# A change to a kernel

A Trainium2 kernel in raw Bass. Each change is traced through the code before it is run; then its result is given, and at the end why.

## The inputs

From the reference program:

~~~python
D_MODEL = 1024
BATCH = 1
SEQ = 256
DEPTH = 2
N_MIXERS = 2
N_SSM_LAYERS = (DEPTH + 1) // 2
N_ATTN_LAYERS = DEPTH // 2
SSM_WIDTH = D_MODEL
SSM_GROUP = 16
SSM_GROUPS = SSM_WIDTH // SSM_GROUP
SSM_STATE = 64
DT_MIN = 1e-3
DT_MAX = 1e-1
HEAD_DIM = 128
N_HEADS = D_MODEL // HEAD_DIM
ATTN_WIDTH = N_HEADS * HEAD_DIM
ROT_DIM = HEAD_DIM // 4
ROPE_THETA = 500000.0
MOBA_BLOCK = 256
MOBA_TOPK = 3
Q_CHUNK = 128
NORM_EPS = 1e-6
MLA_HEADS = 8
MLA_NOPE = 64
MLA_ROPE = 32
MLA_V = 64
MLA_Q_RANK = 256
MLA_KV_RANK = 128
Q_BLOCK = 128
CONV_CH = 512
CONV_WIDTH = 31
RET_HEADS = 4
RET_DK = 128
RET_DV = 256
RET_CHUNK = 128
FFN_HIDDEN = -(-8 * D_MODEL // (3 * 256)) * 256
N_BRANCH = 3
ROPE_BASE = 10000.0
EPS = 1e-6
IN_SPLITS = (MLA_Q_RANK, MLA_KV_RANK, MLA_ROPE, 2 * CONV_CH,
             RET_HEADS * RET_DK, RET_HEADS * RET_DK, RET_HEADS * RET_DV, RET_HEADS * RET_DV,
             N_BRANCH * D_MODEL)
_drawn_inputs = setup_inputs
def setup_inputs(seed=0):
    out = dict(first_inputs(seed))
    for name, value in second_inputs(seed + 1).items():
        if name != "x":
            out[name + "_2"] = value
    return out
def setup_inputs(seed=0):
    import zlib
    import numpy as np
    out = dict(_drawn_inputs(seed))
    spreads = {}
    factors = {'norm_g': 3.538,
     'ssm_a_re': 43.493,
     'ssm_b_glu': 8.0,
     'attn_q_gain': 8.0,
     'attn_k_gain': 8.0,
     'ln_ffn_post_2': 16.783,
     'mla_q_norm_2': 21.819,
     'mla_kv_norm_2': 8.0,
     'conv_ln_g_2': 22.512,
     'conv_ln_b_2': 23.856,
     'ret_gn_g_2': 27.552,
     'ln_mix_post_2': 8.0,
     'ln_ffn_pre_2': 3.658,
     'conv_b_dw_2': 8.0,
     'ret_decay_logits_2': 29.72}
    for name, (base, spread) in spreads.items():
        noise = np.random.default_rng([zlib.crc32(name.encode()), seed]).standard_normal(out[name].shape)
        drawn = base * np.exp(spread * noise) if base else spread * noise
        out[name] = __import__('jax').numpy.asarray(drawn.astype(out[name].dtype))
    for name, factor in factors.items():
        out[name] = (out[name] * factor).astype(out[name].dtype)
    return out
~~~

## The kernel

This version passes the check below. Parts that the changes do not touch are left out, as marked.

~~~python
import math
from contextlib import ExitStack
import numpy as np
import concourse.bass as bass
from concourse import mybir
F32 = mybir.dt.float32
F32R = mybir.dt.float32r
I32 = mybir.dt.int32
ALU = mybir.AluOpType
ACT = mybir.ActivationFunctionType
AX = mybir.AxisListType.X
P = 128
SEQ = 256
TT = SEQ // P
D = 1024
DT = D // P
# ... lines 17 to 37 left out
FCH = 256
# ... lines 39 to 82 left out
    half = dim // 2
# ... lines 84 to 86 left out
C_ID, C_MASK = 0, 128
# ... lines 88 to 96 left out
NORMS = ["hn", "h1"] + [f"L{l}.{n}" for l in range(DEPTH2) for n in ("h", "h2")]
# ... lines 98 to 126 left out
def build(nc, stream, consts, x_in, ssm_ab, ssm_ldt, ssm_bc, rows, qk_gain, positions, decay, conv_p, lat_gain, out):
# ... lines 128 to 142 left out
    with ctx:
        def sb(name, shape, dt=F32, scope=None):
            return (scope or ctx).enter_context(nc.sbuf_tensor(name, shape, dt))
        def sem(name):
            return ctx.enter_context(nc.semaphore(name))
# ... lines 148 to 170 left out
        before = [max((m for m in range(n) if place[m] == place[n]), default=None) for n in range(NS)]
# ... lines 172 to 182 left out
        ident = const[:, C_ID:C_ID + P]
        xT = sb("x_T", [P, TT, D])
        hT = sb("h_T", [P, TT, D])
# ... lines 186 to 198 left out
        f_hi = sb("act_F_hi", [P, DT, SEQ], F32R)
        f_lo = sb("act_F_lo", [P, DT, SEQ], F32R)
# ... lines 201 to 295 left out
        turned_bank = [ctx.enter_context(nc.psum_tensor(f"turned{i}", [P, 512], F32)) for i in range(2)]
        mixed_bank = [ctx.enter_context(nc.psum_tensor(f"mixed{i}", [P, 512], F32)) for i in range(2)]
# ... lines 298 to 320 left out
        turned = sem("turned_ready")
        turned_hi = sem("turned_hi_made")
        turned_lo = sem("turned_lo_made")
        mixed = sem("mixed_ready")
        dt_exp = sem("dt_exp")
        norm_sums = sem("norm_sums")
        norm_roots = sem("norm_roots")
        rows_normed = sem("rows_normed")
        ssm_rates = sem("ssm_rates")
        ssm_mag = sem("ssm_mag")
        decay_abs = sem("decay_abs")
        decay_exp = sem("decay_exp")
        angles = sem("angles")
        sines = sem("sines")
# ... lines 335 to 404 left out
        ret_g_gained = sem("ret_g_gained")
# ... lines 406 to 414 left out
        mix_scaled = sem("mix_scaled")
# ... lines 416 to 435 left out
        mix_at, turn_at = {}, {}
        no_high = []
        def highs(n):
            return n + 1 - sum(m <= n for m in no_high)
# ... lines 440 to 450 left out
        def reader_of(name, t):
            l, kind, i = split_name(name)
            n = 2 * i + t + 1
            return {
# ... lines 455 to 464 left out
                "mla_o.": (mla_weighed, 4 * l + n), "conv_o.": (conv_weighed, 4 * l + n),
                "ret_o.": (ret_weighed, 4 * l + n),
                "out.": (mix_scaled, 4 * l + n), "down.": (ffn_scaled, 4 * l + n),
# ... lines 468 to 477 stand in the diff
        def gain_row(eng, name):
            n = gain_no[name]
            eng.wait_ge(gain_in[n % 2], 16 * (n // 2))
# ... lines 481 to 490 left out
        def bank_of(eng, name, t):
            c = table[name]
            if t == 0 and name in tiled:
                eng.wait_ge(first_tile, tiled[name])
# ... lines 495 to 503 stand in the diff
        def conv_part(b):
            return conv_F[:, 2 * b:2 * b + 2, PAD:PAD + SEQ]
        def glu_part(i, t):
# ... lines 507 to 509 left out
        def _(pe):
# ... lines 511 to 513 left out
            def whole_slot(s, par, first, last, tiles=range(TT)):
                pe.wait_ge(raw_in[place[pos]], landed(pos))
                w = s["width"]
                for t in tiles:
# ... lines 518 to 520 left out
                    for kk in range(s["nk"]):
                        k = s["k"] + kk
                        i = pe.matmul(acc[par][t][:, 0:w], f0[:, k, t * P:(t + 1) * P], whole(pos, slice(kk * w, (kk + 1) * w)),
                                      start=first and kk == 0, stop=last and kk == s["nk"] - 1)
                return i
            def wait_turned(n):
                if n > DT // 2:
                    pe.wait_ge(turned_lo, n - DT // 2)
                else:
                    pe.wait_ge(turned_hi, n)
# ... lines 531 to 597 left out
            def by_tile(n, before):
                nonlocal pos
                a = pos
                for t in range(TT):
                    for j in range(n):
                        pos = a + j if t else a
                        for step in before.get((t, j), ()):
                            step()
                        name = slots[a + j]["chunk"]
                        i = tile_slot(a + j, t)
                        if t == TT - 1:
                            i.then_inc(slot_used, 1)
                        elif name in tiled and a + j == table[name]["end"] - 1:
                            i.then_inc(first_tile, 1)
                for j in range(n):
                    name = slots[a + j]["chunk"]
                    acc_user[table[name]["par"]] = name
                pos = a + n
            def turn_tile(name, t, half, src, ready):
                n = len(turn_at)
                turn_at[f"{name}.{t}.{half}"] = (n, pos)
                if n >= 2:
                    wait_turned(n - 1)
                pe.wait_ge(*ready(t, half))
# ... lines 622 to 629 stand in the diff
                if mix_user[n % 2]:
                    pe.wait_ge(mix_user[n % 2][0], mix_user[n % 2][1])
                mix_user[n % 2] = (who, value)
                return mixed_bank[n % 2]
            def turn(name, ktiles, src, ready, feeds=False, behind=1, begin=0):
                start = len(turn_at)
# ... lines 636 to 642 left out
                for k in range(begin, ktiles, 2):
                    n = len(turn_at)
                    turn_at[f"{name}.{k // 2}"] = (n, pos)
                    if n >= 2:
                        wait_turned(n - 1)
                    for t in range(TT):
                        who, value = ready(t, k)
# ... lines 650 to 652 left out
                    i.then_inc(turned, 1)
# ... lines 654 to 657 left out
            def split_made():
                wait_turned(len(turn_at))
            def tiles_of(tensor):
                return lambda t, k: tensor[:, t, k * P:(k + 1) * P]
            pe.wait_ge(consts_in, 16)
            pe.wait_ge(col_rows_in, 32)
            pe.transpose(mixed_bank[0][:, 0:2 * DT], col_rows[:, :], const[0:2 * DT, C_ID:C_ID + 2 * DT]).then_inc(cols_turned, 1)
# ... lines 665 to 677 left out
            def taps(qd):
# ... lines 679 to 690 left out
                i.then_inc(mixed, 1)
                turned_b(qd, 0)
            def turned_b(qd, n):
# ... lines 694 to 697 left out
                i.then_inc(mixed, 1)
            def turned_taps_and_b(qd):
# ... lines 700 to 703 left out
                i.then_inc(mixed, 1)
                for n in range(1, 4):
                    turned_b(qd, n)
            def turned_u(qd):
# ... lines 708 to 711 left out
                i.then_inc(mixed, 1)
# ... lines 713 to 752 left out
            def turned_y(part):
                for t in range(TT):
                    pe.wait_ge(y_landed[part], 16 * TT)
# ... lines 756 to 760 left out
                i.then_inc(mixed, 1)
            def glu_slot(part):
                pe.wait_ge(y_lo_made, part + 1)
# ... lines 764 to 806 left out
            turned_y(3)
            glu_slot(2)
            def turner(name, src, ready):
# ... lines 810 to 824 stand in the diff
                    h, done = i - 1, base + i
                    if i < n_heads:
                        pe.wait_ge(*roped(i))
                        b = mix(f"{tag}.qk{i}", qk_copied, done + 1)
                        for n, src in enumerate((src_q, src_k)):
                            for t in range(TT):
                                x = pe.transpose(b[0:dk, (2 * n + t) * P:(2 * n + t + 1) * P], src(t, i), ident)
                        x.then_inc(mixed, 1)
                    gap()
                    if i > 0:
                        pe.wait_ge(probs_scaled, 2 * done)
                        b = mix(f"{tag}.pt{h}", probs_T_copied, done)
                        for qt in range(TT):
                            for kt in range(qt + 1 if masked else TT):
                                n = kt + qt if masked else 2 * kt + qt
                                x = pe.transpose(b[:, n * P:(n + 1) * P], probs[:, h % 2, qt, kt * P:(kt + 1) * P], ident)
                        x.then_inc(mixed, 1)
                    if i < n_heads:
                        pe.wait_ge(qk_copied, done + 1)
# ... lines 844 to 848 left out
                        x.then_inc(mixed, 1)
                    for step in ahead[0:1] if i == n_heads else ():
                        step()
                    gap()
                    for step in ahead[1:2] if i == n_heads else ():
                        step()
                    if i > 0 and (masked or h % 2):
                        pe.wait_ge(probs_T_copied, done)
# ... lines 857 to 861 left out
            def attn_product(h, probs):
                pe.wait_ge(v_copied, 2 * (h // 4) + 2)
                b = mix(f"attn.o{h}", *((outs_copied, h + 1) if h < HEADS - 2 else (attn_rows, h - HEADS // 2 + 2)))
                pt = a_pt[:, h % 2, :, :, :].rearrange("p a b c -> p (a b c)")
                pe.matmul(b[:, 0:SEQ], vT[:, 0, h * HD:(h + 1) * HD], pt[:, 0:SEQ], start=True, stop=False)
                pe.matmul(b[:, P:SEQ], vT[:, 1, h * HD:(h + 1) * HD], pt[:, SEQ:CAUSAL], start=False, stop=True).then_inc(mixed, 1)
            heads("attn", HEADS, HD, lambda t, h: qT[:, t, h * HD:(h + 1) * HD], lambda t, h: kT[:, t, h * HD:(h + 1) * HD],
# ... lines 869 to 878 stand in the diff
                split_made()
                run(12)
                pe.wait_ge(mla_roped, 2 * TT * (l + 1))
# ... lines 882 to 885 left out
                def mla_product(h, _):
                    n = len(turn_at)
                    turn_at[f"L{l}.mla.pair{h // 2}"] = (n, pos)
                    wait_turned(n - 1)
                    for kt in range(TT):
                        for e in range(2):
                            x = pe.matmul(turned_bank[n % 2][MV * e:MV * (e + 1), 0:SEQ], mv[:, kt, h - 1 + e, :],
                                          m_pt[:, e, kt, :, :].rearrange("p q k -> p (q k)"), start=(kt == 0),
                                          stop=(kt == TT - 1), skip_group_check=True)
                    x.then_inc(turned, 1)
                fillers = [36]
                def turned_ret_qk(h):
# ... lines 898 to 902 left out
                    x.then_inc(mixed, 1)
# ... lines 904 to 910 left out
                for t in range(TT):
# ... lines 912 to 917 left out
                    x.then_inc(turned, 1)
                run(2)
                pe.wait_ge(ret_v_copied, 4 * (l + 1))
                for h in range(RH + 1):
                    if h < RH:
# ... lines 923 to 927 left out
                        x.then_inc(mixed, 1)
                    if h > 0:
# ... lines 930 to 935 left out
                        x.then_inc(mixed, 1)
                wait_turned(turn_at[f"L{l}.cback1"][0] + 1)
                for n in range(2):
# ... lines 939 to 943 left out
                    x.then_inc(mixed, 1)
# ... lines 945 to 947 left out
                def turn_ro(k):
                    fed.append(len(turn_at) + 1)
                    turn(f"L{l}.ro", k + 2, tiles_of(hT), lambda t, k: (ret_rows, 4 * l + 2 * (k // 4) + t + 1), begin=k)
# ... lines 951 to 963 left out
                go, have = turner(f"L{l}.merged", lambda t, k: gates[:, 0, t, k * P:(k + 1) * P],
                                  lambda t, half: (merged, 4 * l + 2 * half + t + 1))
                by_tile(2, {(0, 1): [go(0, 0)], (1, 0): [go(1, 0)], (1, 1): [go(0, 1)]})
# ... lines 967 to 974 stand in the diff
                for kk in range(2):
                    for t in range(TT):
                        x = pe.transpose(b[:, kk * SEQ + t * P:kk * SEQ + (t + 1) * P],
                                         ffn_h[:, 0, t * FCH + kk * P:t * FCH + (kk + 1) * P], ident)
                x.then_inc(mixed, 1)
# ... lines 980 to 984 left out
                by_tile(4, {})
                if l + 1 < DEPTH2:
                    go, have = norm_turner(f"L{l + 1}.h", 4 + 2 * l)
            assert pos == NS, (pos, NS)
        @block.sync
        def _(sp):
# ... lines 991 to 1015 left out
            for s, d in enumerate(slots):
# ... lines 1017 to 1035 left out
                sp.dma_start(whole(s, slice(0, n)), src).then_inc(*loaded(s))
# ... lines 1037 to 1042 left out
        def _(act):
            pos = 0
            def make_hi(s):
# ... lines 1046 to 1051 left out
                act.activation(high(s, slice(0, n)), whole(s, slice(0, n)), ACT.Copy).then_inc(hi_made, 1)
            splits = splitter(make_hi)
            def take(name):
                n, p = mix_at[name]
                splits(p + AHEAD)
                act.wait_ge(mixed, n + 1)
# ... lines 1058 to 1064 left out
            def turn_hi(name, dst, ktiles, scale=1.0, k0=0, begin=0, ahead=AHEAD):
                for k in range(begin, ktiles, 2):
                    n, p = turn_at[f"{name}.{k // 2}"]
                    splits(p + ahead)
                    act.wait_ge(turned, n + 1)
                    nk = min(2, ktiles - k)
                    act.activation(dst[:, k0 + k:k0 + k + nk, :], turned_bank[n % 2][:, 0:nk * SEQ].rearrange("p (k t) -> p k t", t=SEQ),
                                   ACT.Copy, scale=scale).then_inc(turned_hi, 1)
            last_squares = None
            def squares(src, total, done, value, scale=1.0, out=junk):
# ... lines 1075 to 1077 left out
                act.activation(out[:, 0:src.shape[1]], src, ACT.Square, scale=scale, accum_out=total).then_inc(done, 1)
                last_squares = (done, value)
            norms_squared = Count()
            norms_squared.n = TT
            def norm_square(name, t, half, ready, value):
                act.wait_ge(ready, value)
# ... lines 1084 to 1089 stand in the diff
                act.wait_ge(turned, n + 1)
                act.activation(f_hi[:, 4 * half:4 * half + 4, t * P:(t + 1) * P],
                               turned_bank[n % 2][:, :].rearrange("p (k t) -> p k t", t=P),
                               ACT.Copy, scale=scale).then_inc(turned_hi, 1)
            def evac(name, tiles=range(TT)):
                l, kind, i = split_name(name)
                cols = slice(i * 512, (i + 1) * 512)
                odd = slice((i % 2) * 512, (i % 2 + 1) * 512)
# ... lines 1098 to 1100 left out
                for t in tiles:
                    b = bank_of(act, name, t)
                    read, value = who[t][0], who[t][1]
                    if kind == "ssm_in." and i < 2:
                        act.wait_ge(norm_roots, 1)
                        act.activation(uT[:, t, cols], b, ACT.Copy, scale=stats_of("hn", 6)[:, 2 + t:3 + t]).then_inc(read, 1)
# ... lines 1107 to 1117 left out
                    elif kind == "attn_in." and i < 6:
                        act.activation(vT[:, t, odd], b, ACT.Copy).then_inc(read, 1)
                    elif kind == "attn_in.":
                        act.activation(z_heads(i, t), b, ACT.Tanh, scale=0.5).then_inc(attn_z_tanh, 1)
                    elif kind == "lat.":
                        a = stats_of(f"L{l}.lat", 8)
                        act.activation(cT[:, t, :], b, ACT.Copy).then_inc(read, 1)
# ... lines 1125 to 1127 left out
                    elif kind == "glu." and i == 0:
                        act.activation(conv_part(t), b.rearrange("p (k t) -> p k t", t=SEQ), ACT.Copy, scale=0.5).then_inc(read, 1)
                    elif kind == "glu.":
                        act.activation(conv_t[:, t, :], b, ACT.Tanh, scale=0.5).then_inc(read, 1)
                    elif kind == "uq.":
                        act.activation(mq[:, t, 4 * i:4 * i + 4, :], b.rearrange("p (h d) -> p h d", h=4), ACT.Copy).then_inc(read, 1)
                    elif kind == "ukv.":
                        v = b.rearrange("p (h d) -> p h d", h=4)
                        act.activation(mk[:, t, 4 * i:4 * i + 4, 0:NOPE], v[:, :, 0:NOPE], ACT.Copy)
                        act.activation(mv[:, t, 4 * i:4 * i + 4, :], v[:, :, NOPE:NOPE + MV], ACT.Copy).then_inc(read, 1)
                    elif kind == "ret." and i < 4:
                        act.activation(rv[:, t, odd], b, ACT.Copy).then_inc(read, 1)
# ... lines 1140 to 1164 left out
            def gained(k):
                n = turn_at[f"hn.{k // 2}"][0]
                act.wait_ge(turned, n + 1)
# ... lines 1168 to 1170 left out
                x.then_inc(turned_hi, 1)
# ... lines 1172 to 1229 left out
            def order_u(qd):
                act.wait_ge(u_sub_in[qd % 2], 16 * (qd // 2 + 1))
                if qd > 0:
                    act.wait_ge(mixed, mix_at[f"ssm{qd - 1}.u"][0] + 1)
                act.activation(u_by_group[:, :, :, :], u_sub[:, qd % 2, :, :].rearrange("p m (g c) -> p g m c", c=GROUP), ACT.Copy).then_inc(u_ordered, 1)
            def group_u(qd):
# ... lines 1236 to 1238 left out
                act.activation(u_group_F[:, qd % 2, :, :], b[:, :].rearrange("p (g k) -> p g k", k=P), ACT.Copy).then_inc(u_groups_copied, 1)
# ... lines 1240 to 1306 left out
            tile_hi("yg", 1, 1, 0.125, 4)
# ... lines 1308 to 1313 left out
            def normed_tail(name, x_at):
# ... lines 1315 to 1320 left out
                    norm_square(name, 0, 1, x_updated, x_at + 3)
                else:
                    splits(end)
# ... lines 1324 to 1337 stand in the diff
                end = pos + table[f"L{l}.{kind}1"]["n"]
                splits(end + 3)
                evac(f"L{l}.{kind}1", [0])
                splits(end + 4)
                x_at = 8 * l + (kind == "down.") * 4
# ... lines 1343 to 1355 stand in the diff
            def heads(tag, n_heads, dk, qk, probs, probs_t, stt, base, masked, gap, extra, out, ahead=()):
                def keys(t):
                    return slice(0, P) if masked and t == 0 else slice(0, SEQ)
                def divide(h):
                    act.wait_ge(sums_inverted, base + h + 1)
                    for t in range(TT):
                        act.activation(probs[:, h % 2, t, keys(t)], probs[:, h % 2, t, keys(t)], ACT.Copy,
                                       scale=stt[:, h % 2, 4 + t:5 + t]).then_inc(probs_scaled, 1)
                for i in range(n_heads + 1):
                    if i < n_heads:
                        b = take(f"{tag}.qk{i}")
                        act.activation(qk[0:dk, i % 2, :], b[0:dk, :], ACT.Copy).then_inc(qk_copied, 1)
# ... lines 1368 to 1373 left out
                    if i > 0:
                        b = take(f"{tag}.pt{i - 1}")
                        n = CAUSAL if masked else TT * SEQ
                        act.activation(probs_t[:, (i - 1) % 2, :, :, :].rearrange("p a b c -> p (a b c)")[:, 0:n], b[:, 0:n],
                                       ACT.Copy).then_inc(probs_T_copied, 1)
# ... lines 1379 to 1397 left out
            def attn_hi_of(a, n, gated):
                act.wait_ge(attn_rows, gated)
                act.activation(f_hi[:, a:a + n, :], gF[:, a:a + n, :], ACT.Copy, scale=0.5).then_inc(attn_hi, 1)
            def attn_gap(i, half):
                run(1)
            def attn_out(h):
                if h < HEADS - 2:
# ... lines 1405 to 1408 left out
                    act.activation(gF[:, h, :], b[:, 0:SEQ], ACT.Copy).then_inc(outs_copied, 1)
# ... lines 1410 to 1419 left out
            for l in range(DEPTH2):
# ... lines 1421 to 1441 left out
                def mla_out(h):
                    if h % 2:
                        n, p = turn_at[f"L{l}.mla.pair{h // 2}"]
                        splits(p + AHEAD)
                        act.wait_ge(turned, n + 1)
                        act.activation(mo_hi[:, h // 2, :], turned_bank[n % 2][:, 0:SEQ], ACT.Copy).then_inc(turned_hi, 1)
# ... lines 1448 to 1462 left out
                for h in range(RH):
                    b = take(f"L{l}.ro{h}")
                    o = (rqT, rkT)[h // 2][:, :, (h % 2) * RDV:(h % 2 + 1) * RDV]
                    act.activation(o, b[:, :].rearrange("p (t e) -> p t e", t=TT), ACT.Copy).then_inc(ret_o_copied, 1)
# ... lines 1467 to 1484 left out
                act.activation(cf_hi[:, :, :].rearrange("p k t -> p (k t)"), flat, ACT.Copy, scale=0.5).then_inc(conv_hi, 1)
# ... lines 1486 to 1491 left out
                for c in range(HT // 2 + 1):
                    if c < HT // 2:
                        run(4)
                    if c == 1:
                        act.activation(h2_hi[:, 0:2, :].rearrange("p k t -> p (k t)"), take(f"L{l}.f0")[:, :],
                                       ACT.Copy, scale=0.5).then_inc(hid_hi, 1)
                    elif c > 1:
                        act.wait_ge(ffn_hid, FFN_F * l + c - 1)
                        act.activation(h2_hi[:, 2 * c - 2:2 * c, :].rearrange("p k t -> p (k t)"), ffn_h[:, (c - 1) % 2, :],
                                       ACT.Copy, scale=0.5).then_inc(hid_hi, 1)
# ... lines 1502 to 1507 left out
        def _(dve):
            count = Count()
            pos = 0
            def make_lo(s):
# ... lines 1512 to 1515 left out
                dve.tensor_tensor(low(s, slice(0, n)), whole(s, slice(0, n)), high(s, slice(0, n)).bitcast(F32),
                                  ALU.subtract).then_inc(lo_made, 1)
            splits = splitter(make_lo)
            def take(name):
                n, p = mix_at[name]
                splits(p + AHEAD)
                dve.wait_ge(mixed, n + 1)
# ... lines 1523 to 1529 left out
            def turn_lo(name, hi, lo, ktiles, scale=1.0, k0=0, begin=0, ahead=AHEAD):
                for k in range(begin, ktiles, 2):
                    n, p = turn_at[f"{name}.{k // 2}"]
                    splits(p + ahead)
                    dve.wait_ge(turned_hi, highs(n))
                    nk = min(2, ktiles - k)
                    dve.scalar_tensor_tensor(out=lo[:, k0 + k:k0 + k + nk, :].rearrange("p k t -> p (k t)"),
                                             in0=turned_bank[n % 2][:, 0:nk * SEQ], scalar=scale,
                                             in1=hi[:, k0 + k:k0 + k + nk, :].rearrange("p k t -> p (k t)").bitcast(F32),
                                             op0=ALU.mult, op1=ALU.subtract).then_inc(turned_lo, 1)
            def stt(o, a, s, b, op0=ALU.mult, op1=ALU.mult):
                return dve.scalar_tensor_tensor(out=o, in0=a, scalar=s, in1=b, op0=op0, op1=op1)
            def tt(o, a, b, op):
                return dve.tensor_tensor(o, a, b, op)
            def ts(o, a, s1_, s2_, op0, op1=None):
                return dve.tensor_scalar(o, a, s1_, s2_, op0, op1) if op1 else dve.tensor_scalar(o, a, s1_, s2_, op0)
            def cmul(o_r, o_i, a_r, a_i, b_r, b_i, w):
# ... lines 1547 to 1551 left out
                tt(o_r, w[0], w[1], ALU.subtract).then_inc(dve_steps, count())
                tt(o_i, w[2], w[3], ALU.add).then_inc(dve_steps, count())
                dve.wait_ge(dve_steps, count.n)
            def apply_norm(no, gain, t):
# ... lines 1556 to 1563 stand in the diff
                dve.wait_ge(turned_hi, highs(n))
                part = (slice(None), slice(4 * half, 4 * half + 4), slice(t * P, (t + 1) * P))
                stt(f_lo[part], turned_bank[n % 2][:, :].rearrange("p (k t) -> p k t", t=P), scale,
                    f_hi[part].bitcast(F32), ALU.mult, ALU.subtract).then_inc(turned_lo, 1)
            def evac(name, tiles=range(TT)):
                l, kind, i = split_name(name)
                cols = slice(i * 512, (i + 1) * 512)
                odd = slice((i % 2) * 512, (i % 2 + 1) * 512)
# ... lines 1572 to 1590 left out
                for t in tiles:
# ... lines 1592 to 1620 left out
                    elif kind in ("out.", "down."):
                        dve.wait_ge(post_sums, 8 * l + (kind == "down.") * 4 + 2 * i + t + 1)
                        g = gain_row(dve, f"L{l}.mix_post" if kind == "out." else f"L{l}.ffn_post")
                        tt(hT[:, t, cols], b, g[:, cols], ALU.mult).then_inc(read, 1)
                    elif kind == "ffn." and i == 0:
                        part = slice(t * FCH, (t + 1) * FCH)
                        dve.wait_ge(ffn0_tanh, TT * l + t + 1)
                        stt(ffn_t[:, 0, part], ffn_t[:, 0, part], 1.0, b[:, 0:FCH], ALU.add).then_inc(dve_steps, count())
                        dve.wait_ge(dve_steps, count.n)
                        tt(ffn_h[:, 0, part], ffn_t[:, 0, part], b[:, FCH:2 * FCH], ALU.mult).then_inc(read, 1)
# ... lines 1631 to 1641 left out
            def reduced(ang, turns_w, both):
                n = ang.shape[1]
                for c, quarter in enumerate((0.25, 0.0)):
                    ts(turns_w[:, c * n:(c + 1) * n], ang, 1.0 / TWO_PI, quarter, ALU.mult, ALU.add).then_inc(dve_steps, count())
                dve.wait_ge(dve_steps, count.n)
                ts(turns_w, turns_w, ROUND, ROUND, ALU.add, ALU.subtract).then_inc(dve_steps, count())
# ... lines 1648 to 1836 left out
            def y_lo(part):
                b = mixed_bank[mix_at[f"y{part}"][0] % 2]
                dve.wait_ge(y_hi_made, part + 1)
                two = slice(2 * part, 2 * part + 2)
                stt(f_lo[:, two, :].rearrange("p k t -> p (k t)"), b[:, :], 0.5,
                    f_hi[:, two, :].rearrange("p k t -> p (k t)").bitcast(F32), ALU.mult, ALU.subtract).then_inc(y_lo_made, 1)
# ... lines 1843 to 1874 left out
            def y_gated(part):
                dve.wait_ge(y_landed[part], 16 * TT)
                dve.wait_ge(y_hi_made, part + 1)
# ... lines 1878 to 1891 left out
            def glu_bias(i, t):
                tt(glu_part(i, t), bank_of(dve, f"glu.{i}", t), gain_row(dve, "b_glu")[:, halves[i]], ALU.add).then_inc(glu_biased, 1)
            def glu_gate(i, t):
                dve.wait_ge(glu_tanh, 2 * t + i + 1)
                stt(yT[:, t, halves[i]], glu_part(i, t), 1.0, yT[:, t, halves[i]], ALU.add).then_inc(glu_rows, 1)
# ... lines 1897 to 1904 left out
            tile_lo("yg", 0, 1, 0.125, 2)
# ... lines 1906 to 1908 left out
            tile_lo("yg", 1, 0, 0.125, 3)
            glu_gate(1, 1)
            tile_lo("yg", 1, 1, 0.125, 4)
# ... lines 1912 to 1916 left out
            def normed_tail(name, last, gain):
                nonlocal pos
                no, end = NORMS.index(name), pos + 4
                splits(end)
                for chunk in last:
# ... lines 1922 to 1935 stand in the diff
                dve.wait_ge(mix_scaled if kind == "out." else ffn_scaled, 4 * l + 3 + t)
                dve.wait_ge(post_roots, 4 * l + (kind == "down.") * 2 + t + 1)
                for e in halves:
                    stt(xT[:, t, e], hT[:, t, e], a[:, 6 + t:7 + t], xT[:, t, e], ALU.mult, ALU.add).then_inc(x_normed, 1)
            def post_normed_tail(name, l, kind, gain):
# ... lines 1941 to 1945 left out
                residual(l, kind, 0)
                splits(end + 4)
                if name:
# ... lines 1949 to 1965 stand in the diff
                for t in range(TT):
                    dve.wait_ge(squares_made, 2 * e + t + 1)
                    dve.tensor_reduce(a[:, 4 * t:4 * t + 4], sq[:, t, :].rearrange("p (h d) -> p h d", d=HD), AX, ALU.add).then_inc(squares_summed, 1)
            def qk_rows(i):
                part = slice((i % 2) * 512, (i % 2 + 1) * 512)
                return [(qT, kT)[i // 2][:, t, part].rearrange("p (h d) -> p h d", d=HD) for t in range(TT)]
# ... lines 1972 to 1980 left out
            def qk_rope(i):
# ... lines 1982 to 1995 left out
                for t in range(TT):
                    tt(v[t][:, :, 0:half], w[t][0], w[t][1], ALU.subtract).then_inc(dve_steps, count())
# ... lines 1998 to 2025 left out
            def attn_lo_of(a, n, made):
                dve.wait_ge(attn_hi, made)
                flat = [x[:, a:a + n, :].rearrange("p h q -> p (h q)") for x in (f_lo, gF, f_hi)]
                stt(flat[0], flat[1], 0.5, flat[2].bitcast(F32), ALU.mult, ALU.subtract).then_inc(attn_lo, 1)
            def gate_pair(k):
                dve.wait_ge(outs_copied, 2 * k + 2)
                dve.wait_ge(attn_z_silu, k + 1)
                part = gF[:, 2 * k:2 * k + 2, :].rearrange("p h q -> p (h q)")
                tt(part, part, szF[:, 2 * k:2 * k + 2, :].rearrange("p h q -> p (h q)"), ALU.mult).then_inc(attn_rows, 1)
# ... lines 2035 to 2133 left out
            for l in range(DEPTH2):
# ... lines 2135 to 2246 left out
                for c in range(HT // 2 + 1):
                    if c < HT // 2:
                        run(4)
                    if c > 0:
                        dve.wait_ge(hid_hi, HT // 2 * l + c)
                        hid = ffn_h[:, (c - 1) % 2, :] if c > 1 else mixed_bank[mix_at[f"L{l}.f0"][0] % 2][:, :]
                        stt(h2_lo[:, 2 * c - 2:2 * c, :].rearrange("p k t -> p (k t)"), hid, 0.5,
                            h2_hi[:, 2 * c - 2:2 * c, :].rearrange("p k t -> p (k t)").bitcast(F32), ALU.mult,
                            ALU.subtract).then_inc(hid_lo, 1)
# ... lines 2256 to 2258 left out
        def _(pool):
            count = Count()
            def tt(o, a, b, op):
                return pool.tensor_tensor(o, a, b, op)
            def load_gain(n):
                if n >= 4:
                    pool.wait_ge(GAINS[n - 2][1], GAINS[n - 2][2])
                pool.dma_start(gains[:, n % 2, :], rows[n, :].partition_broadcast(P)).then_inc(gain_in[n % 2], 16)
            def roots(o, sums, size, done):
# ... lines 2268 to 2270 left out
                tt(o, o, minus_half[:, 0:width], ALU.pow).then_inc(done, 1)
            def root_of_sums(a, t, done):
# ... lines 2273 to 2275 left out
                tt(a[:, 6 + t:7 + t], a[:, 4 + t:5 + t], minus_half[:, 0:1], ALU.pow).then_inc(done, 1)
            def root_of_norm(no, t, sums):
                pool.wait_ge(norm_sums, TT + 4 * (no - 1) + sums)
# ... lines 2279 to 2288 left out
            def squared_turn(o, x, done=None):
# ... lines 2290 to 2292 left out
                tt(o[:, 0, :], v[:, 2, :], v[:, 3, :], ALU.subtract).then_inc(pool_steps, count())
                pool.wait_ge(pool_steps, count.n)
                last = pool.tensor_scalar(o[:, 1, :], par[:, 14, :], 2.0, None, ALU.mult)
                if done:
                    last.then_inc(done, 1)
# ... lines 2298 to 2307 left out
            while 4 * n < NSUB:
# ... lines 2309 to 2313 left out
                tt(turn[:, 0, :, n:2 * n], w0[:, 0], w1[:, 1], ALU.subtract).then_inc(pool_steps, count())
                tt(turn[:, 1, :, n:2 * n], w1[:, 0], w0[:, 1], ALU.add).then_inc(pool_steps, count())
                pool.wait_ge(pool_steps, count.n)
                if n == 2:
                    a = stats_of("hn", 6)
                    pool.wait_ge(norm_sums, TT)
                    roots(a[:, 2:4], a[:, 0:2], D, norm_roots)
# ... lines 2321 to 2328 left out
            pool.dma_start(lgw[:, 5, :], decay.partition_broadcast(P)).then_inc(qk_gain_in, 16)
            load_gain(2)
            load_gain(3)
# ... lines 2332 to 2338 stand in the diff
                pool.wait_ge(squares_summed, 2 * n + 2)
                a = stats_of(f"qk{i}", 16)
                roots(a[:, 8:16], a[:, 0:8], HD, qk_roots)
            load_gain(5)
            for l in range(DEPTH2):
# ... lines 2344 to 2358 left out
                tt(ret_g[:, :, :], ret_g[:, :, :], g.unsqueeze(1).broadcast_to([P, TT, D]), ALU.mult).then_inc(ret_g_gained, 1)
# ... lines 2360 to 2374 left out
                for kind in ("out.", "down."):
                    a = stats_of(f"L{l}.{kind}post", 8)
                    no = 2 * l + (kind == "down.")
                    for t in range(TT):
                        pool.wait_ge(post_sums, 4 * no + 3 + t)
# ... lines 2380 to 2462 left out
~~~

## The check

Each version is built for the chip and then run in the instruction-level simulator with its race detector on. The run must end, and the outputs must be finite and agree with the reference within bounds. A version can fail by a data race, a semaphore race, a deadlock, NaN or inf, wrong values, a read of memory that it has not written, or a refusal by the build. The simulator fills memory that was never written with NaN and refuses most reads of bytes that still belong to an earlier tile. The race detector takes semaphore waits and drains, with what follows from them, as order. Queue order serves between TensorE's matmuls and transposes, except in the row-tile case below; on another engine it does not order a compute instruction's write after an earlier compute instruction's read, whatever the distance. It also counts as data races, when nothing orders them, two engines on one PSUM bank and 32-partition quadrant, reads included; two matmuls from different row tiles of one tiling mode into one bank and quadrant; and two Pool instructions in which different Q7 cores both read or both write the same 16 partitions, the cores being counted from each operand's start partition. A wait on an engine's compute instruction covers its earlier compute instructions. Most reads of SBUF or PSUM bytes last written under another tensor's name are refused, padding included.

## Change 1, to the kernel above

~~~diff
--- before.py
+++ after.py
@@ -468,10 +468,10 @@
                 "ffn.": (ffn0_hid, TT * l + t + 1) if i == 0 else (ffn_gated if t == 0 else ffn_hid, FFN_F * l + i),
             }[kind]
         GAINS = [("norm0", None, 0), ("d_skip", None, 0), ("b_glu", glu_biased, 4),
-                 ("norm1", rows_normed, 4)]
+                 ("norm1", rows_normed, 8)]
         for l in range(DEPTH2):
-            GAINS += [(f"L{l}.mix_pre", rows_normed, 8 + 8 * l), (f"L{l}.gn", ret_g_gained, l + 1),
-                      (f"L{l}.mix_post", mix_scaled, 4 * l + 4), (f"L{l}.ffn_pre", rows_normed, 12 + 8 * l),
+            GAINS += [(f"L{l}.mix_pre", rows_normed, 16 + 16 * l), (f"L{l}.gn", ret_g_gained, l + 1),
+                      (f"L{l}.mix_post", mix_scaled, 4 * l + 4), (f"L{l}.ffn_pre", rows_normed, 24 + 16 * l),
                       (f"L{l}.ffn_post", ffn_scaled, 4 * l + 4)]
         gain_no = {g[0]: n for n, g in enumerate(GAINS)}
         gain_in = [sem(f"gain_in{i}") for i in range(2)]
@@ -495,9 +495,12 @@
             else:
                 eng.wait_ge(slot_used, c["end"])
             return acc[c["par"]][t][:, 0:c["width"]]
-        def normed(no, t, half):
-            return 4 * (no - 1) + 2 * t + half + 1
+        def normed(no, t, quarter):
+            return 8 * (no - 1) + 4 * t + quarter + 1
         halves = [slice(h * (D // 2), (h + 1) * (D // 2)) for h in range(2)]
+        quarters = [slice(q * (D // 4), (q + 1) * (D // 4)) for q in range(4)]
+        def quarter_of_bank(n, q):
+            return turned_bank[n % 2][:, (q // 2) * 2 * P:(q // 2 + 1) * 2 * P]
         def z_heads(i, t):
             a = 4 * (i - 6) + 2 * t
             return szF[:, a:a + 2, :].rearrange("p h q -> p (h q)")
@@ -622,8 +625,18 @@
                 for kk in range(4):
                     i = pe.transpose(turned_bank[n % 2][:, kk * P:(kk + 1) * P], src(t, 4 * half + kk), ident)
                 i.then_inc(turned, 1)
-            def tile_ready(name, t, half):
-                wait_turned(turn_at[f"{name}.{t}.{half}"][0] + 1)
+            def turn_quarter(name, t, q, ready):
+                n = len(turn_at)
+                turn_at[f"{name}.{t}.{q}"] = (n, pos)
+                if q < 2:
+                    wait_turned(n - 1)
+                pe.wait_ge(*ready(t, q))
+                b = quarter_of_bank(n, q)
+                for kk in range(2):
+                    i = pe.transpose(b[:, kk * P:(kk + 1) * P], hT[:, t, (2 * q + kk) * P:(2 * q + kk + 1) * P], ident)
+                i.then_inc(turned, 1)
+            def tile_ready(name, t, part):
+                wait_turned(turn_at[f"{name}.{t}.{part}"][0] + 1)
             def mix(name, who, value):
                 n = len(mix_at)
                 mix_at[name] = (n, pos)
@@ -810,15 +823,19 @@
                 return (lambda t, half: lambda: turn_tile(name, t, half, src, ready),
                         lambda t, half: lambda: tile_ready(name, t, half))
             def norm_turner(name, no):
-                return turner(name, tiles_of(hT), lambda t, half: (rows_normed, normed(no, t, half)))
+                ready = lambda t, q: (rows_normed, normed(no, t, q))
+                return (lambda t: [lambda q=q: turn_quarter(name, t, q, ready) for q in range(4)],
+                        lambda t, q: lambda: tile_ready(name, t, q))
             go, have = turner("yg", tiles_of(yT), lambda t, half: (glu_rows, 2 * t + half + 1))
             by_tile(2, {(0, 0): [lambda: pe.wait_ge(y_lo_made, PARTS)], (1, 1): [go(0, 0)]})
             by_tile(4, {(0, 0): [go(0, 1), have(0, 0)], (0, 1): [go(1, 0)], (0, 2): [have(0, 1)],
                         (1, 0): [have(1, 0), go(1, 1)], (1, 2): [have(1, 1)]})
+            def quarters_had(go, have, begin):
+                return {(0, 0): begin + [have(0, 0)], (0, 1): [have(0, 1)], (0, 2): [have(0, 2)], (0, 3): [have(0, 3)] + go(1),
+                        (1, 0): [have(1, 0)], (1, 1): [have(1, 1)], (1, 2): [have(1, 2)], (1, 3): [have(1, 3)]}
             go, have = norm_turner("h1", 1)
-            by_tile(4, {(1, 3): [go(0, 0), go(0, 1)]})
-            by_tile(4, {(0, 0): [have(0, 0)], (0, 2): [have(0, 1)], (0, 3): [go(1, 0), go(1, 1)],
-                        (1, 0): [have(1, 0)], (1, 2): [have(1, 1)]})
+            by_tile(4, {(1, 3): go(0)})
+            by_tile(4, quarters_had(go, have, []))
             run(ATTN_AHEAD - 4)
             def heads(tag, n_heads, dk, src_q, src_k, qk, probs, probs_t, base, masked, roped, gap, product, ahead=()):
                 for i in range(n_heads + 1):
@@ -869,10 +886,9 @@
                   a_qk, a_p, a_pt, 0, True, lambda h: (attn_qk_roped, 4 * (h // 4) + 4), attn_gap, attn_product)
             go, have = norm_turner("L0.h", 2)
             by_tile(4, {(0, 0): [lambda: pe.wait_ge(attn_lo, HEADS // 2 - 1)], (0, 2): [lambda: pe.wait_ge(attn_lo, HEADS // 2 + 1)],
-                        (1, 3): [go(0, 0), go(0, 1)]})
+                        (1, 3): go(0)})
             for l in range(DEPTH2):
-                by_tile(4, {(0, 0): [go(0, 0), go(0, 1), have(0, 0)] if l else [have(0, 0)], (0, 2): [have(0, 1)],
-                            (0, 3): [go(1, 0), go(1, 1)], (1, 0): [have(1, 0)], (1, 2): [have(1, 1)]})
+                by_tile(4, quarters_had(go, have, go(0) if l else []))
                 run(7)
                 turn(f"L{l}.lat", 3, tiles_of(cnT), lambda t, k: (lat_rows, 2 * l + t + 1))
                 run(1)
@@ -967,8 +983,7 @@
                 by_tile(4, {(0, 0): [have(0, 0)], (0, 2): [have(0, 1), go(1, 1)], (1, 0): [have(1, 0)], (1, 2): [have(1, 1)]})
                 by_tile(4, {})
                 go, have = norm_turner(f"L{l}.h2", 3 + 2 * l)
-                by_tile(4, {(0, 0): [go(0, 0), go(0, 1), have(0, 0)], (0, 2): [have(0, 1)],
-                            (0, 3): [go(1, 0), go(1, 1)], (1, 0): [have(1, 0)], (1, 2): [have(1, 1)]})
+                by_tile(4, quarters_had(go, have, go(0)))
                 run(4)
                 pe.wait_ge(ffn0_hid, TT * (l + 1))
                 b = mix(f"L{l}.f0", hid_lo, HT // 2 * l + 1)
@@ -1084,6 +1099,12 @@
                 norms_squared()
                 a = stats_of(name, 8)
                 squares(xT[:, t, halves[half]], a[:, 2 * t + half:2 * t + half + 1], norm_sums, norms_squared.n, D ** -0.5)
+            def quarter_hi(name, t, q, ahead):
+                n, p = turn_at[f"{name}.{t}.{q}"]
+                splits(p + ahead)
+                act.wait_ge(turned, n + 1)
+                act.activation(f_hi[:, 2 * q:2 * q + 2, t * P:(t + 1) * P], quarter_of_bank(n, q).rearrange("p (k t) -> p k t", t=P),
+                               ACT.Copy).then_inc(turned_hi, 1)
             def tile_hi(name, t, half, scale=1.0, ahead=AHEAD):
                 n, p = turn_at[f"{name}.{t}.{half}"]
                 splits(p + ahead)
@@ -1324,14 +1345,14 @@
                     for half in range(2):
                         norm_square(name, 0, half, x_updated, x_at + half + 1)
                 splits(end + 2)
-                for half in range(2):
-                    tile_hi(name, 0, half, ahead=3)
+                for q in range(4):
+                    quarter_hi(name, 0, q, ahead=3)
                 splits(end + 3)
                 if name != "h1":
                     norm_square(name, 1, 0, x_updated, x_at + 3)
                 norm_square(name, 1, 1, x_updated, x_at + 4)
-                for half in range(2):
-                    tile_hi(name, 1, half, ahead=4)
+                for q in range(4):
+                    quarter_hi(name, 1, q, ahead=4)
                 pos = end
             def post_normed_tail(name, l, kind, no):
                 nonlocal pos
@@ -1343,13 +1364,13 @@
                 for half in range(2):
                     norm_square(name, 0, half, x_normed, x_at + half + 1)
                 evac(f"L{l}.{kind}1", [1])
-                for half in range(2):
-                    tile_hi(name, 0, half, ahead=2)
+                for q in range(4):
+                    quarter_hi(name, 0, q, ahead=2)
                 for half in range(2):
                     norm_square(name, 1, half, x_normed, x_at + half + 3)
                 splits(end + 5)
-                for half in range(2):
-                    tile_hi(name, 1, half, ahead=4)
+                for q in range(4):
+                    quarter_hi(name, 1, q, ahead=4)
                 pos = end
             normed_tail("h1", 0)
             run(ATTN_AHEAD)
@@ -1556,8 +1577,15 @@
                 g = gain_row(dve, gain)
                 a = stats_of(NORMS[no], 8)
                 dve.wait_ge(norm_roots, 2 * no + t + 1)
-                for e in halves:
+                for e in quarters:
                     stt(hT[:, t, e], xT[:, t, e], a[:, 6 + t:7 + t], g[:, e]).then_inc(rows_normed, 1)
+            def quarter_lo(name, t, q, ahead):
+                n, p = turn_at[f"{name}.{t}.{q}"]
+                splits(p + ahead)
+                dve.wait_ge(turned_hi, highs(n))
+                part = (slice(None), slice(2 * q, 2 * q + 2), slice(t * P, (t + 1) * P))
+                tt(f_lo[part], quarter_of_bank(n, q).rearrange("p (k t) -> p k t", t=P), f_hi[part].bitcast(F32),
+                   ALU.subtract).then_inc(turned_lo, 1)
             def tile_lo(name, t, half, scale=1.0, ahead=AHEAD):
                 n, p = turn_at[f"{name}.{t}.{half}"]
                 splits(p + ahead)
@@ -1922,14 +1950,16 @@
                     evac(chunk, [0])
                 splits(end + 1)
                 apply_norm(no, gain, 0)
-                for half in range(2):
-                    tile_lo(name, 0, half, ahead=3)
+                for q in range(2):
+                    quarter_lo(name, 0, q, ahead=3)
                 for chunk in last:
                     evac(chunk, [1])
+                for q in range(2, 4):
+                    quarter_lo(name, 0, q, ahead=3)
                 splits(end + 3)
                 apply_norm(no, gain, 1)
-                for half in range(2):
-                    tile_lo(name, 1, half, ahead=4)
+                for q in range(4):
+                    quarter_lo(name, 1, q, ahead=4)
                 pos = end
             def residual(l, kind, t):
                 a = stats_of(f"L{l}.{kind}post", 8)
@@ -1949,17 +1979,18 @@
                     no = NORMS.index(name)
                     dve.wait_ge(x_normed, 8 * l + (kind == "down.") * 4 + 2)
                     apply_norm(no, gain, 0)
+                    for q in range(2):
+                        quarter_lo(name, 0, q, ahead=2)
                 evac(last, [1])
-                if name:
-                    for half in range(2):
-                        tile_lo(name, 0, half, ahead=2)
                 residual(l, kind, 1)
                 if name:
+                    for q in range(2, 4):
+                        quarter_lo(name, 0, q, ahead=2)
                     dve.wait_ge(x_normed, 8 * l + (kind == "down.") * 4 + 4)
                     apply_norm(no, gain, 1)
                     splits(end + 5)
-                    for half in range(2):
-                        tile_lo(name, 1, half, ahead=4)
+                    for q in range(4):
+                        quarter_lo(name, 1, q, ahead=4)
                 pos = end
             def qk_sums(i):
                 a, e = stats_of(f"qk{i}", 16), QK_NO[i]
@@ -2332,7 +2363,7 @@
             load_gain(4)
             for t in range(TT):
                 root_of_norm(1, t, 3 + t)
-            pool.wait_ge(rows_normed, 4)
+            pool.wait_ge(rows_normed, 8)
             for n in range(2):
                 pool.dma_start(qkg[:, n, :], qk_gain[n, :].partition_broadcast(P)).then_inc(qk_gain_in, 16)
             for i, n in QK_NO.items():
~~~

### Trace

1. The hunks, in order.
- `GAINS`: the `rows_normed` thresholds are doubled.
- `normed` counts 8 per norm; `quarters` are 256 columns wide; `quarter_of_bank(n, q)` is half `q // 2` of `turned_bank[n % 2]`.
- PE: `turn_quarter` makes two transposes of `hT` into that half, waits `wait_turned(n - 1)` only `if q < 2`, and increments `turned` once.
- `norm_turner` and `quarters_had`: four turns per tile, and `have(t, q)` before slot q. They are used for `h1`, `L0.h`, `L{l}.h` and `L{l}.h2`.
- ACT: `quarter_hi` reads the half bank, writes two k-tiles of `f_hi` and increments `turned_hi`; both tails call it four times per tile.
- DVE: `apply_norm` increments `rows_normed` four times per tile; `quarter_lo` reads the half bank, writes `f_lo` and increments `turned_lo`; both tails are reordered.
- Pool: `rows_normed` wait goes from 4 to 8.

2. Counts of `rows_normed`. Norm `no` adds 2 tiles × 4 = 8, so it ends at 8·no. `norm1` is no = 1: 8. `L{l}.mix_pre` is no = 2 + 2l: 16 + 16l. `L{l}.ffn_pre` is no = 3 + 2l: 24 + 16l. `normed(1, 0, 0)` = 1, `normed(1, 1, 3)` = 8, `normed(5, 1, 3)` = 40 = 24 + 16. The thresholds and the Pool wait agree with the increments.

3. The meaning of `wait_turned(n)`. For `n > DT // 2` it waits `turned_lo >= n - 4`, so turn m is finished by its last reader when `turned_lo` reaches m − 3. `wait_turned(n - 1)` therefore covers turn n − 2, the last user of the same bank, and `tile_ready` with n + 1 covers turn n itself. Each quarter turn adds one to `turned`, one to `turned_hi` and one to `turned_lo`, so the numbering stays aligned.

4. Layout for one tile, with n0 the number of the q = 0 turn and A = `turned_bank[n0 % 2]`, B the other bank.
- q = 0: n0, bank A, columns 0:256.
- q = 1: n0 + 1, bank B, columns 0:256.
- q = 2: n0 + 2, bank A, columns 256:512.
- q = 3: n0 + 3, bank B, columns 256:512.
Each `turned_bank` is `[P, 512]` F32, 2 KiB per partition, one whole bank, and every access of these quarter turns spans all 128 partitions. Writer and readers use the same `quarter_of_bank(n, q)`; k-tiles `2 * q + kk` land in `f_hi[:, 2 * q:2 * q + 2, ...]`. Shapes are [128, 2, 128] on all operands, and `quarter_lo` takes one PSUM input. The dropped scale was 1.0 for these names. The data mapping holds.

5. Is the q = 2 write into bank A ordered against the readers of q = 0 in bank A? PE runs `go(0)` as four `turn_quarter` calls with no step between them. For `h1`, t = 0:
- q = 0 waits `wait_turned(n0 - 1)` and `rows_normed >= 1`, writes A, `turned` = n0 + 1.
- q = 1 waits `wait_turned(n0)`, which covers turn n0 − 1, and `rows_normed >= 2`.
- q = 2 skips `wait_turned` and waits only `rows_normed >= 3`, then writes A[256:512].
- q = 3 waits only `rows_normed >= 4`, then writes B[256:512].
ACT's `quarter_hi(name, 0, 0)` has `act.wait_ge(turned, n + 1)`, met by n0 + 1, which the q = 0 transpose gives. It then reads A[0:256] while the q = 2 transposes are free to write A.

6. Could `rows_normed >= 3` carry an order from ACT's read? The increment comes from the third `stt` of `apply_norm(no, gain, 0)`. In `normed_tail` that call stands before `quarter_lo(name, 0, 0, ahead=3)`, which holds the first `dve.wait_ge(turned_hi, highs(n))` for turn n0. So DVE has seen nothing of ACT's read when it increments to 3, and PE learns nothing of it. In the other direction ACT's wait at n0 + 1 does not cover the q = 2 transposes, which give n0 + 3. The `splits(p + 3)` call comes before the read; its body is left out, but PE's `pos` does not move inside `go(0)`, and the passing order has `tile_hi(name, 0, half, ahead=3)` precede `have(0, 0)`. No printed line orders the pair either way.

7. Do disjoint columns help? The Trainium skill, page "PSUM — Partial Sum Buffer", states that a different address in the same bank and quadrant still collides and that the guard must be by bank and quadrant. The check counts two engines on one bank and quadrant as a data race. The PE write of A[256:512] and the ACT read of A[0:256] share bank A on all four quadrants, so this is such a race. The same holds for q = 3 against `quarter_hi` of q = 1 in bank B.

8. Further pairs in the same banks. `quarter_lo` for q = 0 waits `turned_hi` for turn n0 only, so its read of A is unordered with the q = 2 transposes. ACT's `quarter_hi` for q = 2 waits `turned >= n0 + 3`, which no longer follows from `turned_lo` of turn n0, so ACT and DVE both read A unordered; reads count. The removed `turn_tile` path had `wait_turned(n - 1)` on every turn, which closed all three pairs.

9. Tile 1 and later norms. `go(1)` sits at (0, 3) after `have(0, 3)`, which covers turn n0 + 3; q = 0 and q = 1 of tile 1 are thus clear of tile 0. Its q = 2 waits only `rows_normed >= 7` and repeats the fault, as does the last norm, `L1.h2`, at 35 and 39. After a tile, a following `turn` with n = n0 + 8 waits for turn n0 + 6, the last user of its bank, which closes that hand-over.

10. Does a deadlock come earlier? In `normed_tail`, DVE runs `apply_norm` tile 0, then `quarter_lo` q = 0, 1, which need PE at step (1, 3) of the preceding `by_tile`; slots (1, 0) to (1, 2) need only earlier work, as in the old order where `tile_lo` also preceded `evac(chunk, [1])`. PE then finishes slot (1, 3), `evac(chunk, [1])` proceeds, and q = 2, 3 follow. The body of `tile_slot` is left out, including any wait on the accumulator's reader. For `h1` the race of step 5 arises before PE reaches those later slots, so it is met first regardless.

11. The moved `quarter_lo` in `post_normed_tail` now precedes `evac(last, [1])` on DVE. ACT runs `evac(..., [1])` before `quarter_hi`, needing PE's slots only. `go(0)` comes at (0, 0) of the next `by_tile`, after `by_tile(4, {})` has finished, and needs `rows_normed` from `apply_norm` tile 0, already issued. No cycle shows there.

12. Is the `f_hi` overwrite safe? For `h1`, `quarter_hi` q = 0 writes `f_hi[:, 0:2, 0:128]` after `turned` from PE, which follows PE's tile-0 matmuls of the previous `by_tile`; tile 1's columns 128:256 are untouched. `have(t, q)` before slot q supplies k-tiles 2q, 2q + 1, finer than the old halves and consistent with four slots over 8 k-tiles.

13. Weighing. Counts, shapes and values hold, the build has nothing new to refuse, and no cycle appears in the printed lines. The missing wait for `q >= 2` leaves PE, ACT and DVE unordered on one PSUM bank, and this rests on absent semaphore edges, so it holds on every schedule. The forecast is a data race at the first quarter-turned norm, `h1` tile 0, between the q = 2 transposes and the read in `quarter_hi` or `quarter_lo` of q = 0 in `turned_bank[n0 % 2]`.

Verdict before the run: it fails with a data race (chance of passing: 4 in 100).

### Result

The version failed with a data race.

~~~text
PsumBankConflict: PSUM bank conflict (core 0): PE WRITE(turned0) and the earlier Activation READ(turned0) both use PSUM bank 4, partitions 0-31, and nothing orders them: the earlier instruction is Activation instruction #131 and engine PE is only synchronized with Activation instructions through #129.
Prior Instruction I-9210 : ACT Activation wait:S[turned_ready]>=9 out=[dt.float32r@act_F_hi_set:[[2048, 128], [256, 2], [1, 128]]] in=[dt.float32@turned0_set:[[512, 128], [1, 256]], 0, 1, 0] func=ActivationFunctionType.Copy  update:S[turned_hi_made]++1
Current Instruction I-1141 :  PE Matmult wait:S[rows_normed]>=3 out=[dt.float32@turned0_set+256:[[512, 128], [1, 128]]] in=[dt.float32@consts_set:[[1680, 128], [1, 128]], dt.float32@h_T_set+512:[[2048, 128], [1, 128]]] start_tensor_calc=True stop_tensor_calc=True is_transpose=True tile_size=(128, 128) tile_position=(0, 0) 
~~~

## Trying a fix

Step 5 found this: the PE write to `turned0` columns 256:512, waiting only `rows_normed` >= 3, is the q = 2 turn; Activation #131, waiting `turned_ready` >= 9, reads q = 0. PE covers only #129. Every quarter turn needs `wait_turned(n - 1)`; q = 3 has the same gap.

~~~diff
--- before.py
+++ after.py
@@ -629,6 +629,5 @@
                 n = len(turn_at)
                 turn_at[f"{name}.{t}.{q}"] = (n, pos)
-                if q < 2:
-                    wait_turned(n - 1)
+                wait_turned(n - 1)
                 pe.wait_ge(*ready(t, q))
                 b = quarter_of_bank(n, q)
~~~

With the wait on all four turns, PE writes a bank only after ACT and DVE have read its previous quarter; those reads are then ordered too. The risk is a deadlock, but both tails issue `quarter_lo` 0 and 1 before `evac` of tile 1, and tile 1's readers follow `splits` calls that already preceded any slot release. Counts are unchanged. A hidden fault in the reordered tails or in left-out lines remains possible, so a pass is likely, not certain. Chance of passing: 86 in 100.

The patched version passed the check.

The pass confirms that `wait_turned(n - 1)` on all four turns closes the reported pair and leaves no deadlock; it was not run on a chip. The patch cures the fault for both tiles and all norms, since they share `turn_quarter`. It gives up the overlap of the q = 2 transposes with the readers of q = 0, and of the q = 3 transposes with the readers of q = 1; the quarter turns themselves stay, and q = 2 may still run beside the readers of q = 1, which are in the other bank. The trace's words on `splits`, and the try's clause that `splits` calls "already preceded any slot release", rest on left-out bodies, and the printed lines do not show them. What the printed lines show is that for tile 0 the added waits of q = 2 and q = 3 need only `quarter_lo` of q = 0 and q = 1, which DVE issues before `evac` of tile 1 in both tails.

## Why change 1 failed

The rule comes from the Trainium skill, page "PSUM — Partial Sum Buffer": two engines on one bank and quadrant collide even at different addresses. A chip is harmed if the accesses overlap in time: that page reports error status 1004 and wrong data for colliding readers (not run here). Before the change, `turn_tile` called `wait_turned(n - 1)` on every turn with `n >= 2`, so a bank's last readers were done before PE wrote it again.

The trace in hindsight. The forecast was right, and by the real cause. Steps 5 to 7 decided it. The message settles step 13's "`quarter_hi` or `quarter_lo`" as `quarter_hi`. Step 6 rested on the left-out body of `splits`; the message confirms it gave no order. Steps 10 and 12 rested on left-out bodies too, `tile_slot` among them; the patched version ended without a deadlock or a race there. The further pairs of steps 7 to 9 were not reported; in the patched version the wait on each quarter turn orders them.

To carry over. When a change packs two results into halves of one PSUM bank and skips the reuse wait for the second, check that the second TensorE write is ordered by a semaphore against every ScalarE and VectorE reader of the first. Between two engines, disjoint columns in one bank and quadrant give no protection.
